# A change to a kernel

A Trainium2 kernel in raw Bass. Each change is traced through the code before it is run; then its result is given, and at the end why.

## The inputs

From the reference program:

~~~python
D_MODEL = 1024
BATCH = 1
SEQ = 256
DEPTH = 2
DEC_BATCH = 8
DEC_SEQ = 4
PAST_LEN = 256
PAGE_SIZE = 128
HEAD_DIM = 64
H_A = 8
H_B = 8
KV_B = 2
G_B = H_B // KV_B
H_IDX = 8
D_IDX = 64
MOBA_BLOCK = 256
MOBA_TOPK = 3
DSA_TOPK = 256
NUM_BUCKETS = 32
MAX_DISTANCE = 128
D_CONV = D_MODEL
CONV_W = 3
N_GROUPS = 4
EXPERTS_PER_GROUP = 8
N_EXPERTS = N_GROUPS * EXPERTS_PER_GROUP
EXPERT_TOPK = 2
D_EXPERT = D_MODEL // 2
EXPERT_ROWS = 128
MOBA_Q_CHUNK = 32
DSA_Q_CHUNK = 128
LN_EPS = 1e-5
N_ATTN_LAYERS = (DEPTH + 1) // 2
N_CONV_LAYERS = DEPTH // 2
ATTN_COLS = (H_A * HEAD_DIM, H_A * HEAD_DIM, H_A * HEAD_DIM,
             H_B * HEAD_DIM, KV_B * HEAD_DIM, KV_B * HEAD_DIM,
             H_IDX * D_IDX, D_IDX, H_IDX)
ATTN_SPLITS = tuple(int(s) for s in np.cumsum(ATTN_COLS)[:-1])
ATTN_IN = sum(ATTN_COLS)
ATTN_OUT = (H_A + H_B) * HEAD_DIM
kernel_name = 'hybrid_moba_dsa_shortconv_hmoe_step'
F32 = jnp.float32
~~~

The reference program's inputs, by name, type and shape:

~~~text
x_prompt: float32 [1, 256, 1024]
x_sample: float32 [8, 4, 1024]
cache_k_a: float32 [1, 20, 128, 8, 64]
cache_v_a: float32 [1, 20, 128, 8, 64]
cache_k_b: float32 [1, 20, 128, 2, 64]
cache_v_b: float32 [1, 20, 128, 2, 64]
cache_k_idx: float32 [1, 20, 128, 64]
state_conv: float32 [1, 8, 2, 1024]
page_table: int32 [8, 2]
rel_bias: float32 [32, 16]
w_attn_in: float32 [1, 1024, 2888]
w_attn_out: float32 [1, 1024, 1024]
w_conv_in: float32 [1, 1024, 3072]
conv_w: float32 [1, 3, 1024]
w_conv_out: float32 [1, 1024, 1024]
w_router_group: float32 [2, 1024, 4]
b_router_group: float32 [2, 4]
w_router_expert: float32 [2, 1024, 32]
b_router_expert: float32 [2, 32]
w_exp_gate: float32 [2, 32, 1024, 512]
w_exp_up: float32 [2, 32, 1024, 512]
w_exp_down: float32 [2, 32, 512, 1024]
ln_g: float32 [2, 2, 1024]
ln_b: float32 [2, 2, 1024]
~~~

## The kernel

This version passes the check below. Parts that the changes do not touch are left out, as marked.

~~~python
import math
from contextlib import ExitStack
import numpy as np
import concourse.bass as bass
from concourse import mybir
F32 = mybir.dt.float32
I32 = mybir.dt.int32
U32 = mybir.dt.uint32
ALU = mybir.AluOpType
ACT = mybir.ActivationFunctionType
AX = mybir.AxisListType
D = 1024
DC = D // 128
SEQ = 256
DEC_B, DEC_T = 8, 4
# ... lines 16 to 21 stand in the diff
PAST, PAGE = 256, 128
N_PAGES = PAST // PAGE
NK_S = PAST + DEC_T
HD, HA, HB, KVB, HI = 64, 8, 8, 2, 8
# ... lines 26 to 33 left out
NEG, TAKEN = -1e30, -3e38
ATTN_IN = 2888
NE, NG, EPG, FE = 32, 4, 8, 512
FC = FE // 128
CAP = 64
PASSES = -(-NTOK // CAP)
SLOTS = PASSES * NE * CAP
# ... lines 41 to 82 left out
def build(nc, t, stage=99):
    with ExitStack() as ctx:
        build_in(nc, t, ctx, stage)
def build_in(nc, t, ctx, stage):
    def sem(name):
        return ctx.enter_context(nc.semaphore(name))
    TOTAL = 53200
    mem = ctx.enter_context(nc.sbuf_tensor("mem", [128, TOTAL], F32))
    def region(lo, hi):
        at = [lo]
        def take(*dims):
# ... lines 94 to 96 left out
            assert at[0] <= hi, (lo, hi, at[0])
# ... lines 98 to 100 left out
                a = a.rearrange("p (" + " ".join(names) + ") -> p " + " ".join(names), **sizes)
            return a
# ... lines 103 to 109 stand in the diff
    XT = common(DC, NTOK)
    LNP = common(2, D)
    WR = common(DEPTH, DC, NG + NE)
    RBI = common(DEPTH, NG + NE)
    SLOTI, SLOTM, TOKI, IDXI, IDXC, FLAG = common(6), common(6), common(3), common(NE // 2), common(4), common(2)
# ... lines 115 to 122 stand in the diff
    WG = [s[:, 0:4096].rearrange("p (c f) -> p c f", c=DC) for s in slots]
    WU = [s[:, 4096:8192].rearrange("p (c f) -> p c f", c=DC) for s in slots]
    WD = [s[:, 8192:12288].rearrange("p (c n) -> p c n", c=FC) for s in slots]
    slot0 = region(S0, S0 + SLOT)
    WOUT, V, KTOK = slot0(DC, D), slot0(3, 648), slot0(3, 704)
# ... lines 128 to 130 left out
    QKVT, BM = att_rest(19, NTOK), att_rest(17, 256)
    PB, COMB = att_rest(5, 256), att_rest(4, 256)
    YT = XT
# ... lines 134 to 146 left out
    MX, SUM, RIN = work(32), work(32), work(32)
# ... lines 148 to 154 left out
    YG = region(WORK, S0)(4, D)
    WC = [slots[2 * (k // 3)][:, 4096 * (k % 3):4096 * (k % 3 + 1)].rearrange("p (c n) -> p c n", c=DC) for k in range(6)]
    WCO = region(S0 + SLOT, TOTAL)(DC, D)
    ULT = region(S0 + SLOT + 8192, TOTAL)(D)
    cv = region(WORK, S0)
    ZT, UB, HSB, CB = cv(DC, NTOK), cv(2, SEQ + 2 + DEC_B * 6), cv(2, NTOK), cv(2, NTOK)
    behind_yg = region(WORK + 4 * D, S0)
    SCW, SCT, UL = behind_yg(D), behind_yg(DC, 19), behind_yg(DC, 18)
    bank = [ctx.enter_context(nc.psum_tensor(f"bank{i}", [128, 512], F32)) for i in range(8)]
    table_d = nc.dram_tensor("bias_table", [128, 17, TABLE_W], F32).ap()
    xrows_d = [nc.dram_tensor(f"x_rows{i}", [NTOK, D], F32).ap() for i in range(DEPTH)]
# ... lines 166 to 168 left out
    ld_const, ld_x, ld_small, ld_rb, ld_ln, ld_pt, ld_wout = (sem("ld_" + n) for n in ("const", "x", "small", "rb", "ln", "pt", "wout"))
    ld_win = [sem(f"ld_win{k}") for k in range(3)]
    st_rows, st_out, st_tab, ld_bias, ld_state = (sem(n) for n in ("st_rows", "st_out", "st_tab", "ld_bias", "ld_state"))
    act_own, dve_own, pool_own = sem("act_own"), sem("dve_own"), sem("pool_own")
    rb_zero, rb_set, tab_psum, tab_sb = (sem(n) for n in ("rb_zero", "rb_set", "tab_psum", "tab_sb"))
    xT_psum, xT_evac, proj_psum, proj_evac = (sem(n) for n in ("xT_psum", "xT_evac", "proj_psum", "proj_evac"))
# ... lines 175 to 185 left out
    op_psum, op_added, ln_stat, ln_rstd, ln_done = (sem(n) for n in ("op_psum", "op_added", "ln_stat", "ln_rstd", "ln_done"))
    ro_psum, ro_top, ro_exp, ro_hot, ro_rank, ro_slot = (sem("ro_" + n) for n in ("psum", "top", "exp", "hot", "rank", "slot"))
    st_x, zero_set, st_zero, scattered, ld_tok, tok_f, tok_T, tok_idx = (
        sem(n) for n in ("st_x", "zero_set", "st_zero", "scattered", "ld_tok", "tok_f", "tok_T", "tok_idx"))
# ... lines 190 to 196 left out
    ygath = [sem(f"ygath{k}") for k in range(4)]
    y_used, pe_passed, pool_passed = sem("y_used"), sem("pe_passed"), sem("pool_passed")
    ld_wc = [sem(f"ld_wc{k}") for k in range(2)]
    cv_in_T, cv_in, cv_psum, cv_h, cv_u, cv_z, cv_lT, cv_lsb = (
# ... lines 201 to 204 left out
        def link(ins):
            n[0] += 1
            ins.then_inc(own, 1)
            eng.wait_ge(own, n[0])
        return link
    def wait(eng, s, value):
        if isinstance(value, int) and value <= 0:
            return
        eng.wait_ge(s, value)
# ... lines 214 to 219 left out
        before = sum(1 for e in range(layer * NE) if slot_of(0, e) == slot_of(layer, u))
# ... lines 221 to 224 left out
        before = layer * sum(1 for q in range(NE // 2) if q % 3 == v % 3)
        return 16 * (before + i + 1)
    def ygath_count(layer, j):
        return 16 * (layer * (2 if j % 4 < 2 else 1) + j // 4 + 1)
    AHEAD, NP, NSB = 3, 5, 4
    S_BANKS = (0, 1, 6, 7)
    tiled = "(t p) n -> p t n"
# ... lines 232 to 235 left out
    def _(sp):
# ... lines 237 to 241 left out
        for k, (lo, n) in enumerate(W_BLOCKS):
# ... lines 243 to 268 left out
        for caches, buf, ld in ((k_caches, KRAW, ld_k), (v_caches, VRAW, ld_v)):
# ... lines 270 to 283 left out
        def load_expert(layer, i, u, free=None):
            e, k = number(i, u), slot_of(layer, u)
            if free is not None:
                wait(sp, gu_psum, free)
            sp.dma_start(WG[k], t["w_exp_gate"][layer, e].rearrange("(p c) f -> p c f", c=DC)).then_inc(ld_wg[k], 16)
            sp.dma_start(WU[k], t["w_exp_up"][layer, e].rearrange("(p c) f -> p c f", c=DC)).then_inc(ld_wu[k], 16)
            if free is not None:
                wait(sp, dn_psum, free)
            sp.dma_start(WD[k], t["w_exp_down"][layer, e].rearrange("(c p) n -> p c n", p=128)).then_inc(ld_wd[k], 16)
# ... lines 293 to 301 stand in the diff
            with sp.Fori(1, NE // 6) as i:
                for u in range(6):
# ... lines 304 to 329 left out
        def load_conv(half):
            for part in range(3):
                lo = part * D + half * 512
# ... lines 333 to 339 left out
        sp.wait_ge(ln_done, 6)
        load_ln(2)
        sp.dma_start(WCO, t["w_conv_out"][0].rearrange("(c p) n -> p c n", p=128)).then_inc(ld_wout, 16)
# ... lines 343 to 346 left out
        sp.wait_ge(cv_lsb, 1)
        sp.dma_start(t["new_conv_prompt"].rearrange("l b t d -> (l b t) d"), ULT[0:2, :]).then_inc(st_out, 16)
        sp.dma_start(t["new_conv_sample"].rearrange("l b t d -> (l b t) d"), ULT[2:18, :]).then_inc(st_out, 16)
# ... lines 350 to 359 stand in the diff
        nc.gpsimd.memset(ZERO.bitcast(I32), NTOK).then_inc(zero_set, 1)
        nc.gpsimd.memset(NEGH, -0.5).then_inc(zero_set, 1)
        pool.wait_ge(zero_set, 2)
        for layer in range(DEPTH):
            pool.dma_start(slot_tok_d[layer].rearrange("(p n) o -> p (n o)", p=128), ZERO.bitcast(I32)).then_inc(st_zero, 16)
        pool.wait_ge(proj_evac, len(PROJ))
        for u in range(2 * HB):
# ... lines 367 to 371 left out
            wait(pool, att_scored, 2 * HA + u - 3)
            nc.gpsimd.tensor_tensor(COMB[:, u % 4, 0:n], BM[:, h, 256 - n:256] if qt == 0 else BM[:, h, 0:n],
                                    SELM[:, qt, 0:n], ALU.add).then_inc(comb_ready, 1)
        for b in range(DEC_B):
            lo = SEQ + DEC_T * b
            wait(pool, smp_S, b - 1)
            nc.gpsimd.tensor_copy(KTB[b % 2][:, 0:4, PAST:NK_S], QKVT[:, KA:KA + 4, lo:lo + DEC_T])
            nc.gpsimd.tensor_copy(KTB[b % 2][:, 4, PAST:NK_S], QKVT[:, KB, lo:lo + DEC_T])
# ... lines 380 to 393 stand in the diff
                pool.wait_ge(zero_set, 3)
            for i, (_, n) in enumerate(TILES):
                for k in range(2):
                    pool.indirect_dma_start(
                        out=slot_tok_d[layer], out_offset=bass.IndirectOffsetOnAxis(ap=SLOTI[0:n, 2 * i + k:2 * i + k + 1].bitcast(I32), axis=0),
                        in_=TOKI[0:n, i:i + 1].bitcast(I32), in_offset=None).then_inc(scattered, 16)
            pool.wait_ge(scattered, 96 * (layer + 1))
# ... lines 401 to 407 stand in the diff
                wait(pool, xg_T, base // 2 + q - 2)
                nc.gpsimd.tensor_copy(IDXC[0:2 * CAP, v:v + 1].bitcast(I32), IDXI[0:2 * CAP, bass.ds(q, 1)].bitcast(I32)).then_inc(idx_cur, 1)
                pool.wait_ge(idx_cur, base // 2 + q + 1)
                pool.sem_inc(pool_passed, 1)
                pool.indirect_dma_start(
                    out=XG[0:2 * CAP, v, :], out_offset=None, in_=xrows_d[layer],
                    in_offset=bass.IndirectOffsetOnAxis(ap=IDXC[0:2 * CAP, v:v + 1].bitcast(I32), axis=0),
                    bounds_check=NTOK - 1, oob_is_err=False).then_inc(gath[v], 16)
# ... lines 416 to 424 left out
            with pool.If(full > 0):
                with pool.Fori(1, PASSES) as r:
                    with pool.Fori(0, NE) as e:
                        n = (r - 1) * NE + e
                        pool.wait_ge(s["T"], n)
                        pool.dma_start(IDXC[0:CAP, 0:1].bitcast(I32), slot_tok_d[layer][bass.ds((r * NE + e) * CAP, CAP)]).then_inc(s["tok"], 16)
                        pool.wait_ge(s["tok"], 16 * (n + 1))
                        pool.sem_inc(pool_passed, 1)
                        pool.indirect_dma_start(
                            out=XG[0:CAP, 0, :], out_offset=None, in_=xrows_d[layer],
                            in_offset=bass.IndirectOffsetOnAxis(ap=IDXC[0:CAP, 0:1].bitcast(I32), axis=0),
                            bounds_check=NTOK - 1, oob_is_err=False).then_inc(s["gath"], 16)
                pool.wait_ge(s["st"], 16 * n_more)
            with pool.Else():
                pool.nop()
# ... lines 440 to 459 stand in the diff
        if stage < 6:
            return
        experts(0)
        if stage < 8:
            return
        rstd(2)
        experts(1)
    @block.scalar
    def _(act):
        link = linker(act, act_own)
        def copy(out, in_):
            return nc.scalar.copy(out, in_)
# ... lines 472 to 476 left out
        for i in range(DEPTH):
            act.dma_start(WR[:, i, :, 0:NG], t["w_router_group"][i].rearrange("(c p) n -> p c n", p=128)).then_inc(ld_small, 16)
            act.dma_start(WR[:, i, :, NG:NG + NE], t["w_router_expert"][i].rearrange("(c p) n -> p c n", p=128)).then_inc(ld_small, 16)
            act.dma_start(RBI[:, i, 0:NG], t["b_router_group"][i].partition_broadcast(128)).then_inc(ld_small, 16)
            act.dma_start(RBI[:, i, NG:NG + NE], t["b_router_expert"][i].partition_broadcast(128)).then_inc(ld_small, 16)
        def load_biases():
            act.wait_ge(st_tab, 16)
            def skew(offset, dims):
                return bass.AP(tensor=table_d.tensor, offset=offset, ap=dims)
            pitch = 17 * TABLE_W
            act.dma_start(BM, skew(DIST0 - 128, [[pitch - 1, 128], [TABLE_W, 17], [1, 256]])).then_inc(ld_bias, 16)
            for q in range(4):
                for g in range(2):
# ... lines 490 to 499 stand in the diff
        act.dma_start(table_d.rearrange("p h n -> h p n"), TAB[0:17, :].unsqueeze(1).to_broadcast([17, 128, TABLE_W])).then_inc(st_tab, 16)
        evac_xT(0)
        for g, (_, _, n, chunk, tile, col) in enumerate(PROJ):
# ... lines 503 to 506 left out
            if chunk is None:
                rows = TILES[tile][1]
                copy(V[0:rows, tile, col:col + n], src[0:rows, 0:n]).then_inc(proj_evac, 1)
# ... lines 510 to 523 left out
        def exps(u):
            n = 128 * (u % 2 + 1)
            act.wait_ge(att_scored, u + 1)
            nc.scalar.activation(PB[:, u % NP, 0:n], PB[:, u % NP, 0:n], ACT.Exp, bias=MX[:, u:u + 1], scale=-1.0,
                                 accum_out=SUM[:, u:u + 1]).then_inc(att_exp, 1)
# ... lines 529 to 557 left out
        for j in range(4):
            act.wait_ge(smp_scored, j + 1)
            nc.scalar.activation(PS4[:, j, :], PS4[:, j, :], ACT.Exp, bias=SMX[:, j:j + 1],
                                 accum_out=SSUM[:, j:j + 1]).then_inc(smp_exp, 1)
        for j in range(4):
            act.wait_ge(smp_T, j + 1)
            copy(PT[:, j, :, :], bank[j % 4][:, 0:384].rearrange("p (a b) -> p a b", b=128)).then_inc(smp_Tevac, 1)
        act.wait_ge(smp_yT, 1)
        copy(YT[:, :, SEQ:NTOK], bank[0][:, 0:DC * NS].rearrange("p (c n) -> p c n", c=DC)).then_inc(smp_y, 1)
        if stage < 6:
# ... lines 568 to 580 stand in the diff
            def gathered(i, v):
                Q = base // 2 + 3 * i + v
                act.wait_ge(xg_T, Q + 1)
                wait(act, gu_psum, 2 * Q - 4)
                for half in range(2):
                    last = copy(XGT[v][:, 4 * half:4 * half + 4, :],
# ... lines 587 to 617 left out
            with act.If(full > 0):
                with act.Fori(1, PASSES) as r:
                    with act.Fori(0, NE) as e:
                        n = (r - 1) * NE + e
                        act.wait_ge(s["T"], n + 1)
                        copy(XGT[0][:, :, 0:CAP], bank[0][:, 0:DC * CAP].rearrange("p (c n) -> p c n", c=DC)).then_inc(s["Tevac"], 1)
# ... lines 624 to 627 left out
                        copy(YO[0:2 * CAP, 0, :], bank[6][0:2 * CAP, :]).then_inc(s["y"], 1)
                        act.wait_ge(s["y"], n + 1)
                        store(n * CAP, ymore_d[layer], YO[0:2 * CAP, 0, :], s["st"])
# ... lines 631 to 645 stand in the diff
            wait(act, cv_u, j - 1)
            copy(HSB[:, k, :], bank[3 * k][:, 0:NTOK]).then_inc(cv_h, 1)
# ... lines 648 to 654 stand in the diff
        link = linker(dve, dve_own)
        V_ = nc.vector
        V_.memset(RB[0:33, :], 0.0).then_inc(rb_set, 1)
        dve.wait_ge(rb_set, 1)
        V_.memset(RB[32:33, :], NEG).then_inc(rb_zero, 1)
        for g in range(6):
# ... lines 661 to 663 left out
            lo, cols = (0, 512) if part == 0 else (512, 192)
            V_.tensor_copy(KTOK[0:n, i, lo:lo + cols], bank[g % 4][0:n, 0:cols]).then_inc(ktok_evac, 1)
# ... lines 666 to 686 left out
        def score(u):
# ... lines 688 to 691 left out
            if h < HA:
                bias = BM[:, h, 128:256] if qt == 0 else BM[:, h, :]
            else:
                dve.wait_ge(comb_ready, u - 2 * HA + 1)
                bias = COMB[:, u % 4, 0:n]
# ... lines 697 to 745 left out
        for j in range(4):
# ... lines 747 to 750 left out
            V_.tensor_tensor(PN[:, j, :].rearrange("p (b q) -> p b q", b=DEC_B),
                             PS4[:, j, PAST:NK_S].unsqueeze(1).to_broadcast([128, DEC_B, DEC_T]),
                             NEW[:, 32 * g:32 * g + 32].rearrange("p (b q) -> p b q", b=DEC_B), ALU.mult).then_inc(smp_p, 1)
        mask = HM.unsqueeze(2).to_broadcast([128, 8, HD])
        for g in range(2):
            dve.wait_ge(smp_O, g + 1)
            V_.tensor_tensor(OM[:, 0, g, :].rearrange("p (h d) -> p h d", h=HA),
                             bank[4 + g][:, :].rearrange("p (h d) -> p h d", h=HA), mask, ALU.mult)
            for kv in range(KVB):
                heads = slice(HB // KVB * kv, HB // KVB * (kv + 1))
                last = V_.tensor_tensor(OM[:, 1, g, :].rearrange("p (h d) -> p h d", h=HB)[:, heads, :],
                                        bank[6 + g][:, HD * kv:HD * kv + HD].unsqueeze(1).to_broadcast([128, HB // KVB, HD]),
                                        mask[:, heads, :], ALU.mult)
# ... lines 764 to 839 stand in the diff
            V_.tensor_copy(IDXI[0:2 * CAP, :].bitcast(I32), bank[6][0:2 * CAP, 0:NE // 2]).then_inc(tok_idx, 1)
        def experts(layer):
            base = NE * layer
            def hidden(i, u):
# ... lines 844 to 846 left out
                V_.tensor_tensor(h, h, bank[2 + k][CAP:2 * CAP, :], ALU.mult).then_inc(h_done, 1)
                dve.wait_ge(ht_T, E + 1)
                wait(dve, dn_psum, E - 1)
# ... lines 850 to 859 left out
            with dve.If(full > 0):
                with dve.Fori(1, PASSES) as r:
                    with dve.Fori(0, NE) as e:
                        n = (r - 1) * NE + e
                        dve.wait_ge(s["silu"], n + 1)
                        V_.tensor_tensor(HID[CAP:2 * CAP, 0, :], HID[CAP:2 * CAP, 0, :], bank[2][CAP:2 * CAP, :], ALU.mult).then_inc(s["h"], 1)
                        dve.wait_ge(s["hT"], n + 1)
                        V_.tensor_copy(HT[:, 0, :, :], bank[4][:, 0:FC * CAP].rearrange("p (f n) -> p f n", f=FC)).then_inc(s["hTe"], 1)
# ... lines 868 to 885 stand in the diff
        experts(0)
        if stage < 8:
# ... lines 888 to 890 left out
        dve.wait_ge(cv_in, 1)
        for j in range(DC):
# ... lines 893 to 900 left out
            V_.tensor_tensor(us[:, :, 2:6], HSB[:, k, SEQ:NTOK].rearrange("p (b q) -> p b q", b=DEC_B),
                             gate_c[:, SEQ:NTOK].rearrange("p (b q) -> p b q", b=DEC_B), ALU.mult).then_inc(cv_u, 1)
            dve.wait_ge(cv_u, j + 1)
            w = [SCT[:, j, 16 + i:17 + i] for i in range(3)]
            V_.tensor_copy(UL[:, j, 0:2], up[:, SEQ:SEQ + 2])
            V_.tensor_copy(UL[:, j, 2:18].rearrange("p (b w) -> p b w", b=DEC_B), us[:, :, 4:6])
            link(V_.tensor_scalar(cp, up[:, 0:SEQ], w[0], None, ALU.mult))
            link(V_.tensor_scalar(cs, us[:, :, 0:4], w[0], None, ALU.mult))
            for i in (1, 2):
# ... lines 910 to 916 stand in the diff
    def _(pe):
        mm = nc.tensor.matmul
        def tr(out, in_, n):
            return nc.tensor.transpose(out, in_, ID[0:n, 0:n] if n is not None else ID[CAP:2 * CAP, CAP:2 * CAP])
# ... lines 921 to 935 stand in the diff
                pe.wait_ge(ld_win[load % 3], 16 * (load // 3 + 1))
            wait(pe, proj_evac, g - 3)
            w = WIN[load % 3][:, :, lo:lo + n]
            out = bank[4 + g % 4]
            for c in range(DC):
                if chunk is None:
                    tok, rows = TILES[tile]
# ... lines 943 to 983 left out
        def values(u):
# ... lines 985 to 988 left out
            col = 64 * h if h < HA else 512 + 64 * ((h - HA) // (HB // KVB))
# ... lines 990 to 1009 left out
        for b in range(DEC_B):
# ... lines 1011 to 1027 left out
            rows = slice(32 * (b % 4), 32 * (b % 4) + 32)
# ... lines 1029 to 1047 left out
        for g in range(2):
            pe.wait_ge(ld_v[g], 16 * 4 * 4)
            for mixer, (lo, n) in enumerate(((0, 512), (512, 128))):
                for kt in range(3):
                    for r in range(4):
                        b, rows = 4 * g + r, slice(32 * r, 32 * r + 32)
# ... lines 1054 to 1058 left out
        for c in range(DC):
            for g in range(2):
                last = mm(bank[0][:, NS * c:NS * c + NS], OM[:, c // 4, g, 128 * (c % 4):128 * (c % 4) + 128],
                          PAT[:, 32 * g:32 * g + 32], start=g == 0, stop=g == 1)
# ... lines 1063 to 1100 stand in the diff
        def experts(layer):
            base = NE * layer
# ... lines 1103 to 1179 left out
                pe.wait_ge(s["st"], 16 * n_more)
            with pe.Else():
# ... lines 1182 to 1201 stand in the diff
                pe.wait_ge(ld_wc[half], 48)
            wait(pe, cv_z, j - 1)
            for part in range(3):
                w = WC[3 * half + part]
# ... lines 1206 to 1210 left out
        pe.wait_ge(cv_in, 1)
        for c in range(DC):
# ... lines 1213 to 1220 stand in the diff
        "w_router_expert", "b_router_expert", "w_exp_gate", "w_exp_up", "w_exp_down", "ln_g", "ln_b"]
_OUTS = [("y_prompt", (1, SEQ, D)), ("y_sample", (DEC_B, DEC_T, D)),
         ("new_k_a_prompt", (1, 1, SEQ, HA, HD)), ("new_v_a_prompt", (1, 1, SEQ, HA, HD)),
         ("new_k_b_prompt", (1, 1, SEQ, KVB, HD)), ("new_v_b_prompt", (1, 1, SEQ, KVB, HD)),
         ("new_k_idx_prompt", (1, 1, SEQ, HD)), ("new_conv_prompt", (1, 1, 2, D)),
# ... lines 1226 to 1243 left out
~~~

## The check

Each version is built for the chip and then run in the instruction-level simulator with its race detector on. The run must end, and the outputs must be finite and agree with the reference within bounds. A version can fail by a data race, a semaphore race, a deadlock, NaN or inf, wrong values, a read of memory that it has not written, or a refusal by the build. The simulator fills memory that was never written with NaN and refuses most reads of bytes that still belong to an earlier tile.

## Change 1, to the kernel above

~~~diff
--- before.py
+++ after.py
@@ -16,6 +16,7 @@
 NS = DEC_B * DEC_T
 NTOK = SEQ + NS
 TILES = [(0, 128), (128, 128), (256, NS)]
+STEPS = (2, 0, 1)
 DEPTH = 2
 ALPHA = (2 * DEPTH) ** 0.25
 EPS = 1e-5
@@ -103,7 +104,7 @@
         return take
     SLOT = 3 * DC * FE
     S0 = TOTAL - 3 * SLOT
-    WORK = 9350
+    WORK = 9390
     common = region(0, WORK)
     CST = common(C_STAY)
     X = common(3, D)
@@ -115,8 +116,9 @@
     ZERO = common(SLOTS // 128)
     NEGH, L8, GT, GATE, EF, RK, QQ, SLOTF = common(1), common(8), common(6), common(6), common(6), common(6), common(6), common(6)
     TOP8, GIX, EIX, GSUM, RR, DEN = common(8), common(8), common(8), common(3), common(3), common(3)
-    HOT, HOTK, LG, PEN, RANKT, TKI, TKF = common(3, NE), common(6, NE), common(NG + NE), common(NG), common(NE), common(2 * CAP), common(2 * CAP)
+    HOT, HOTK, LG, PEN, RANKT, TKI, TKF = common(3, NE), common(6, NE), common(NG + NE), common(NG), common(2, NE), common(2 * CAP), common(2 * CAP)
     STATS, MV, VE, RSTD = common(12), common(3, 2), common(3), common(3)
+    XT_BANKS, LG_BANKS, RK_BANKS = (5, 6), (4, 0, 2), (7, 1, 3)
     ID, TRI, ONE = CST[:, C_ID:C_ID + 128], CST[:, C_TRI:C_TRI + 128], CST[:, C_ONE:C_ONE + 128]
     IOTA = CST[:, C_IOTA:C_IOTA + NE]
     slots = [mem[:, S0 + k * SLOT:S0 + (k + 1) * SLOT] for k in range(3)]
@@ -293,9 +295,10 @@
         def experts(layer):
             base = NE * layer
             load_expert(layer, 0, 2)
-            sp.wait_ge(ln_done, 6 * layer + 3)
-            sp.dma_start(xrows_d[layer][0:SEQ].rearrange(tiled, p=128), X[:, 0:2, :]).then_inc(st_x, 16)
-            sp.dma_start(xrows_d[layer][SEQ:NTOK], X[0:NS, 2, :]).then_inc(st_x, 16)
+            for j, i in enumerate(STEPS):
+                lo, n = TILES[i]
+                sp.wait_ge(ln_done, 6 * layer + j + 1)
+                sp.dma_start(xrows_d[layer][lo:lo + n], X[0:n, i, :]).then_inc(st_x, 16)
             load_ln(2 * layer + 1)
             for u in (3, 4, 5):
                 load_expert(layer, 0, u, base + u - 2)
@@ -350,10 +353,12 @@
         sp.wait_ge(st_out, 32)
         sp.wait_ge(op_psum, 6)
         experts(1)
-        sp.wait_ge(ln_done, 12)
-        sp.dma_start(t["y_prompt"][0].rearrange("(t p) d -> p t d", p=128), X[:, 0:2, :]).then_inc(st_out, 16)
-        sp.dma_start(t["y_sample"].rearrange("b t d -> (b t) d"), X[0:NS, 2, :]).then_inc(st_out, 16)
-        sp.wait_ge(st_out, 64)
+        for j, i in enumerate(STEPS):
+            lo, n = TILES[i]
+            sp.wait_ge(ln_done, 9 + j + 1)
+            out = t["y_prompt"][0, lo:lo + n] if n == 128 else t["y_sample"].rearrange("b t d -> (b t) d")
+            sp.dma_start(out, X[0:n, i, :]).then_inc(st_out, 16)
+        sp.wait_ge(st_out, 80)
     @block.gpsimd
     def _(pool):
         link = linker(pool, pool_own)
@@ -380,14 +385,14 @@
             nc.gpsimd.tensor_copy(KTB[b % 2][0:64, 5, PAST:NK_S], QKVT[0:64, KI, lo:lo + DEC_T]).then_inc(k_new, 1)
         if stage < 5:
             return
-        def rstd(k, tiles=range(3)):
-            for i in tiles:
+        def rstd(k):
+            for j, i in enumerate(STEPS):
                 n = TILES[i][1]
-                pool.wait_ge(ln_stat, 3 * k + i + 1)
+                pool.wait_ge(ln_stat, 3 * k + j + 1)
                 nc.gpsimd.tensor_tensor(RSTD[0:n, i:i + 1], VE[0:n, i:i + 1], NEGH[0:n], ALU.pow).then_inc(ln_rstd, 1)
         def experts(layer):
             base = NE * layer
-            pool.wait_ge(ro_slot, 2 * layer + 2)
+            pool.wait_ge(ro_slot, 2 * layer + 1)
             pool.wait_ge(st_zero, 16 * DEPTH)
             if layer == 0:
                 nc.gpsimd.iota(TOKI.bitcast(I32), pattern=[[128, 3]], base=0, channel_multiplier=1).then_inc(zero_set, 1)
@@ -401,7 +406,7 @@
             pool.dma_start(TKI[0:NE // 2, :].bitcast(I32), slot_tok_d[layer][0:NE * CAP].rearrange("(e j) o -> e (j o)", e=NE // 2)).then_inc(ld_tok, 16)
             nc.gpsimd.memset(XG, 0.0).then_inc(xg_zero, 1)
             pool.wait_ge(tok_idx, layer + 1)
-            pool.wait_ge(st_x, 32 * (layer + 1))
+            pool.wait_ge(st_x, 48 * (layer + 1))
             pool.wait_ge(xg_zero, layer + 1)
             def gather(i, v):
                 q = 3 * i + v
@@ -440,20 +445,21 @@
             for k in range(2):
                 pool.wait_ge(st_y[k], 16 * (NE // 2) * (layer + 1))
             for j in range(6):
-                n = TILES[j // 2][1]
+                i = STEPS[j // 2]
+                n, col = TILES[i][1], 2 * i + j % 2
                 if j >= 4:
                     pool.wait_ge(y_used, 6 * layer + j - 3)
                 with pool.If(full > 0):
                     pool.indirect_dma_start(
                         out=YG[0:n, j % 4, :], out_offset=None, in_=ymore_d[layer],
-                        in_offset=bass.IndirectOffsetOnAxis(ap=SLOTM[0:n, j:j + 1].bitcast(I32), axis=0),
+                        in_offset=bass.IndirectOffsetOnAxis(ap=SLOTM[0:n, col:col + 1].bitcast(I32), axis=0),
                         bounds_check=SLOTS - NE * CAP - 1, oob_is_err=False).then_inc(s["more"], 16)
                     pool.wait_ge(s["more"], 16 * (j + 1))
                 with pool.Else():
                     pool.nop()
                 pool.indirect_dma_start(
                     out=YG[0:n, j % 4, :], out_offset=None, in_=yslot_d[layer],
-                    in_offset=bass.IndirectOffsetOnAxis(ap=SLOTI[0:n, j:j + 1].bitcast(I32), axis=0),
+                    in_offset=bass.IndirectOffsetOnAxis(ap=SLOTI[0:n, col:col + 1].bitcast(I32), axis=0),
                     bounds_check=NE * CAP - 1, oob_is_err=False).then_inc(ygath[j % 4], 16)
             rstd(2 * layer + 1)
         rstd(0)
@@ -490,10 +496,22 @@
                     act.dma_start(SBIAS[32 * q:32 * q + 32, g, :],
                                   skew(DIST0 - PAST + 8 * g * TABLE_W, [[TABLE_W, 8], [pitch - 1, 4], [1, NK_S]])).then_inc(ld_bias, 16)
             act.dma_start(SMASK[0:NS, :], skew(DIST0 - PAST + 16 * TABLE_W, [[4 * pitch, 8], [pitch - 1, 4], [1, NK_S]])).then_inc(ld_bias, 16)
-        def evac_xT(k):
-            for c in range(DC):
-                act.wait_ge(xT_psum, DC * k + c + 1)
-                copy(XT[:, c, :], bank[c % 4][:, 0:NTOK]).then_inc(xT_evac, 1)
+        def evac_xT(k, steps=range(3)):
+            for j in steps:
+                lo, n = TILES[STEPS[j]]
+                for half in range(2):
+                    act.wait_ge(xT_psum, 6 * k + 2 * j + half + 1)
+                    copy(XT[:, 4 * half:4 * half + 4, lo:lo + n],
+                         bank[XT_BANKS[half]][:, :].rearrange("p (c n) -> p c n", c=4)[:, :, 0:n]).then_inc(xT_evac, 1)
+        def route(layer):
+            for j, i in enumerate(STEPS):
+                evac_xT(2 * layer + 1, [j])
+                m, n = 3 * layer + j, TILES[i][1]
+                act.wait_ge(ro_top, 2 * m + 1)
+                nc.scalar.activation(L8[0:n, 0:NG], L8[0:n, 0:NG], ACT.Exp, bias=GT[0:n, 0:1],
+                                     accum_out=GSUM[0:n, i:i + 1]).then_inc(ro_exp, 1)
+                act.wait_ge(ro_top, 2 * m + 2)
+                nc.scalar.activation(RR[0:n, i:i + 1], TOP8[0:n, 1:2], ACT.Exp, bias=GT[0:n, 1:2]).then_inc(ro_exp, 1)
         act.wait_ge(tab_psum, 1)
         copy(TAB[0:17, :], bank[7][0:17, 0:TABLE_W]).then_inc(tab_sb, 1)
         act.wait_ge(tab_sb, 1)
@@ -568,13 +586,6 @@
             return
         def experts(layer):
             base = NE * layer
-            for i in range(3):
-                act.wait_ge(ro_top, 2 * (3 * layer + i) + 1)
-                nc.scalar.activation(L8[0:TILES[i][1], 0:NG], L8[0:TILES[i][1], 0:NG], ACT.Exp, bias=GT[0:TILES[i][1], 0:1],
-                                     accum_out=GSUM[0:TILES[i][1], i:i + 1]).then_inc(ro_exp, 1)
-                act.wait_ge(ro_top, 2 * (3 * layer + i) + 2)
-                nc.scalar.activation(RR[0:TILES[i][1], i:i + 1], TOP8[0:TILES[i][1], 1:2], ACT.Exp,
-                                     bias=GT[0:TILES[i][1], 1:2]).then_inc(ro_exp, 1)
             def store(row0, table, y, done):
                 return act.dma_start(table[bass.ds(row0, CAP)].rearrange("j (h n) -> h j n", h=2),
                                      y).then_inc(done, 16)
@@ -631,15 +642,15 @@
                 act.wait_ge(s["st"], 16 * n_more)
             with act.Else():
                 act.nop()
-        evac_xT(1)
+        route(0)
         experts(0)
         if stage < 8:
             return
         act.dma_start(SCW[0:16, :], t["state_conv"].rearrange("l b w d -> (l b w) d")).then_inc(ld_state, 16)
         act.dma_start(SCW[16:19, :], t["conv_w"][0]).then_inc(ld_state, 16)
+        act.wait_ge(cv_in_T, 1)
+        copy(SCT, bank[7][:, 0:DC * 19].rearrange("p (c n) -> p c n", c=DC)).then_inc(cv_in, 1)
         evac_xT(2)
-        act.wait_ge(cv_in_T, 1)
-        copy(SCT, bank[6][:, 0:DC * 19].rearrange("p (c n) -> p c n", c=DC)).then_inc(cv_in, 1)
         for j in range(DC):
             k = j % 2
             act.wait_ge(cv_psum, 3 * j + 1)
@@ -648,7 +659,7 @@
         act.wait_ge(cv_lT, 1)
         copy(ULT[0:18, 0:512], bank[6][0:18, :])
         copy(ULT[0:18, 512:D], bank[7][0:18, :]).then_inc(cv_lsb, 1)
-        evac_xT(3)
+        route(1)
         experts(1)
     @block.vector
     def _(dve):
@@ -764,76 +775,92 @@
             last.then_inc(smp_cut, 1)
         if stage < 5:
             return
-        def norm_rows(k, i):
+        def norm_rows(k, j):
+            i = STEPS[j]
             n = TILES[i][1]
             x = X[0:n, i, :]
             V_.bn_stats(STATS[0:n, 0:6], X[0:n, i, 0:512])
             link(V_.bn_stats(STATS[0:n, 6:12], X[0:n, i, 512:D]))
             link(V_.bn_aggr(MV[0:n, i, :], STATS[0:n, :]))
             V_.tensor_scalar(VE[0:n, i:i + 1], MV[0:n, i, 1:2], EPS, None, ALU.add).then_inc(ln_stat, 1)
-            dve.wait_ge(ln_rstd, 3 * k + i + 1)
-            link(V_.tensor_scalar(x, x, MV[0:n, i, 0:1], RSTD[0:n, i:i + 1], ALU.subtract, ALU.mult))
             dve.wait_ge(ld_ln, 32 * (k + 1))
-            link(V_.tensor_tensor(x, x, LNP[0:n, 0, :], ALU.mult))
-            V_.tensor_tensor(x, x, LNP[0:n, 1, :], ALU.add).then_inc(ln_done, 1)
-        def mixed(k, first):
+            link(V_.scalar_tensor_tensor(x, x, MV[0:n, i, 0:1], LNP[0:n, 0, :], ALU.subtract, ALU.mult))
+            dve.wait_ge(ln_rstd, 3 * k + j + 1)
+            V_.scalar_tensor_tensor(x, x, RSTD[0:n, i:i + 1], LNP[0:n, 1, :], ALU.mult, ALU.add).then_inc(ln_done, 1)
+        def mixed(layer, j):
+            i = STEPS[j]
+            n = TILES[i][1]
+            dve.wait_ge(op_psum, 3 * layer + j + 1)
+            parts = ([bank[2 * i + half][:, :] for half in range(2)] if n == 128
+                     else [bank[4][NS * r:NS * r + NS, 0:D // 4] for r in range(4)])
+            for r, y in enumerate(parts):
+                w = D // len(parts)
+                x = X[0:n, i, w * r:w * r + w]
+                last = V_.scalar_tensor_tensor(x, x, ALPHA, y, ALU.mult, ALU.add)
+            link(last)
+            norm_rows(2 * layer, j)
+        def choose(layer, j):
+            i, m = STEPS[j], 3 * layer + j
+            n = TILES[i][1]
+            if j > 0:
+                dve.wait_ge(ro_exp, 2 * m)
+            dve.wait_ge(ro_psum, m + 1)
+            link(V_.tensor_tensor(LG[0:n, :], bank[LG_BANKS[j]][0:n, 0:NG + NE], RBI[0:n, layer, :], ALU.add))
+            link(V_.tensor_copy(L8[0:n, 0:NG], LG[0:n, 0:NG]))
+            link(V_.max(TOP8[0:n, :], L8[0:n, :]))
+            link(V_.max_index(GIX[0:n, :].bitcast(U32), TOP8[0:n, :], L8[0:n, :]))
+            V_.tensor_scalar(GT[0:n, 0:1], TOP8[0:n, 0:1], -1.0, None, ALU.mult).then_inc(ro_top, 1)
+            link(V_.tensor_copy(GT[0:n, 2:3], GIX[0:n, 0:1].bitcast(U32)))
+            link(V_.tensor_scalar(PEN[0:n, :], IOTA[0:n, 0:NG], GT[0:n, 2:3], None, ALU.is_equal))
+            link(V_.tensor_scalar(PEN[0:n, :], PEN[0:n, :], -1.0, -NEG, ALU.add, ALU.mult))
+            le = LG[0:n, NG:NG + NE]
+            link(V_.tensor_tensor(le.rearrange("p (g e) -> p g e", g=NG), le.rearrange("p (g e) -> p g e", g=NG),
+                                  PEN[0:n, :].unsqueeze(2).to_broadcast([n, NG, EPG]), ALU.add))
+            link(V_.max(TOP8[0:n, :], le))
+            link(V_.max_index(EIX[0:n, :].bitcast(U32), TOP8[0:n, :], le))
+            V_.tensor_scalar(GT[0:n, 1:2], TOP8[0:n, 0:1], -1.0, None, ALU.mult).then_inc(ro_top, 1)
+            link(V_.tensor_copy(EF[0:n, 2 * i:2 * i + 2], EIX[0:n, 0:2].bitcast(U32)))
+            for k in range(2):
+                link(V_.tensor_scalar(HOTK[0:n, 2 * i + k, :], IOTA[0:n, :], EF[0:n, 2 * i + k:2 * i + k + 1], None, ALU.is_equal))
+            V_.tensor_tensor(HOT[0:n, i, :], HOTK[0:n, 2 * i, :], HOTK[0:n, 2 * i + 1, :], ALU.add).then_inc(ro_hot, 1)
+        def rank(layer, j):
+            i = STEPS[j]
+            n = TILES[i][1]
+            dve.wait_ge(ro_rank, 3 * layer + j + 1)
+            link(V_.tensor_tensor(RANKT[0:n], bank[RK_BANKS[j]][0:n, 0:NE].unsqueeze(1).to_broadcast([n, 2, NE]),
+                                  HOTK[0:n, 2 * i:2 * i + 2, :], ALU.mult))
+            link(V_.tensor_reduce(RK[0:n, 2 * i:2 * i + 2], RANKT[0:n], AX.X, ALU.add))
+        def route(layer):
+            for buf, value in ((L8, NEG), (RK, 0.0), (EF, 0.0), (QQ, 0.0)):
+                last = V_.memset(buf, value)
+            link(last)
+            dve.wait_ge(ld_small, 8 * 16)
+            mixed(layer, 0)
+            mixed(layer, 1)
+            choose(layer, 0)
+            choose(layer, 1)
+            rank(layer, 0)
+            mixed(layer, 2)
+            choose(layer, 2)
+            rank(layer, 1)
+            rank(layer, 2)
+            link(V_.scalar_tensor_tensor(SLOTF, EF, float(CAP), RK, ALU.mult, ALU.add))
+            for r in range(1, PASSES):
+                link(V_.scalar_tensor_tensor(QQ, RK, float(r * CAP), QQ, ALU.is_ge, ALU.add))
+            link(V_.scalar_tensor_tensor(SLOTF, QQ, float(NE * CAP - CAP), SLOTF, ALU.mult, ALU.add))
+            V_.tensor_copy(SLOTI.bitcast(I32), SLOTF).then_inc(ro_slot, 1)
+            link(V_.tensor_scalar(QQ, RK, float(CAP), -float(SLOTS + NE * CAP), ALU.is_lt, ALU.mult))
+            link(V_.tensor_scalar(QQ, QQ, -1.0, -float(NE * CAP), ALU.mult, ALU.add))
+            link(V_.tensor_tensor(SLOTF, SLOTF, QQ, ALU.add))
+            V_.tensor_copy(SLOTM.bitcast(I32), SLOTF)
+            link(V_.tensor_reduce(GT[0:1, 3:4], bank[RK_BANKS[2]][0:1, NE:2 * NE], AX.X, ALU.max))
+            link(V_.tensor_scalar(GT[0:1, 4:5], GT[0:1, 3:4], float(CAP), None, ALU.is_gt))
+            V_.tensor_copy(FLAG[0:1, layer:layer + 1].bitcast(I32), GT[0:1, 4:5]).then_inc(ro_slot, 1)
+            dve.wait_ge(ro_exp, 6 * (layer + 1))
             for i, (_, n) in enumerate(TILES):
-                dve.wait_ge(op_psum, first + i + 1)
-                parts = ([bank[2 * i + half][:, :] for half in range(2)] if n == 128
-                         else [bank[4][NS * r:NS * r + NS, 0:D // 4] for r in range(4)])
-                for r, y in enumerate(parts):
-                    w = D // len(parts)
-                    x = X[0:n, i, w * r:w * r + w]
-                    last = V_.scalar_tensor_tensor(x, x, ALPHA, y, ALU.mult, ALU.add)
-                link(last)
-                norm_rows(k, i)
-        def route(layer):
-            link(V_.memset(L8, NEG))
-            link(V_.memset(RK, 0.0))
-            link(V_.memset(EF, 0.0))
-            dve.wait_ge(ld_small, 8 * 16)
-            for i, (_, n) in enumerate(TILES):
-                m = 3 * layer + i
-                dve.wait_ge(ro_psum, m + 1)
-                link(V_.tensor_tensor(LG[0:n, :], bank[4 + i][0:n, 0:NG + NE], RBI[0:n, layer, :], ALU.add))
-                link(V_.tensor_copy(L8[0:n, 0:NG], LG[0:n, 0:NG]))
-                link(V_.max(TOP8[0:n, :], L8[0:n, :]))
-                link(V_.max_index(GIX[0:n, :].bitcast(U32), TOP8[0:n, :], L8[0:n, :]))
-                V_.tensor_scalar(GT[0:n, 0:1], TOP8[0:n, 0:1], -1.0, None, ALU.mult).then_inc(ro_top, 1)
-                link(V_.tensor_copy(GT[0:n, 2:3], GIX[0:n, 0:1].bitcast(U32)))
-                link(V_.tensor_scalar(PEN[0:n, :], IOTA[0:n, 0:NG], GT[0:n, 2:3], None, ALU.is_equal))
-                link(V_.tensor_scalar(PEN[0:n, :], PEN[0:n, :], -1.0, -NEG, ALU.add, ALU.mult))
-                le = LG[0:n, NG:NG + NE]
-                link(V_.tensor_tensor(le.rearrange("p (g e) -> p g e", g=NG), le.rearrange("p (g e) -> p g e", g=NG),
-                                      PEN[0:n, :].unsqueeze(2).to_broadcast([n, NG, EPG]), ALU.add))
-                link(V_.max(TOP8[0:n, :], le))
-                link(V_.max_index(EIX[0:n, :].bitcast(U32), TOP8[0:n, :], le))
-                V_.tensor_scalar(GT[0:n, 1:2], TOP8[0:n, 0:1], -1.0, None, ALU.mult).then_inc(ro_top, 1)
-                link(V_.tensor_copy(EF[0:n, 2 * i:2 * i + 2], EIX[0:n, 0:2].bitcast(U32)))
-                for k in range(2):
-                    link(V_.tensor_scalar(HOTK[0:n, 2 * i + k, :], IOTA[0:n, :], EF[0:n, 2 * i + k:2 * i + k + 1], None, ALU.is_equal))
-                V_.tensor_tensor(HOT[0:n, i, :], HOTK[0:n, 2 * i, :], HOTK[0:n, 2 * i + 1, :], ALU.add).then_inc(ro_hot, 1)
-                dve.wait_ge(ro_exp, 2 * m + 2)
                 link(V_.tensor_scalar(DEN[0:n, i:i + 1], RR[0:n, i:i + 1], 1.0, GSUM[0:n, i:i + 1], ALU.add, ALU.mult))
                 link(V_.reciprocal(GATE[0:n, 2 * i:2 * i + 1], DEN[0:n, i:i + 1]))
                 link(V_.tensor_tensor(GATE[0:n, 2 * i + 1:2 * i + 2], GATE[0:n, 2 * i:2 * i + 1], RR[0:n, i:i + 1], ALU.mult))
-            dve.wait_ge(ro_rank, 4 * layer + 4)
-            for i, (_, n) in enumerate(TILES):
-                for k in range(2):
-                    link(V_.tensor_tensor(RANKT[0:n, :], bank[7][0:n, 32 * i:32 * i + 32], HOTK[0:n, 2 * i + k, :], ALU.mult))
-                    link(V_.tensor_reduce(RK[0:n, 2 * i + k:2 * i + k + 1], RANKT[0:n, :], AX.X, ALU.add))
-            link(V_.scalar_tensor_tensor(SLOTF, EF, float(CAP), RK, ALU.mult, ALU.add))
-            for r in range(1, PASSES):
-                link(V_.tensor_scalar(QQ, RK, float(r * CAP), float(NE * CAP - CAP), ALU.is_ge, ALU.mult))
-                link(V_.tensor_tensor(SLOTF, SLOTF, QQ, ALU.add))
-            link(V_.tensor_copy(SLOTI.bitcast(I32), SLOTF))
-            link(V_.tensor_scalar(QQ, RK, float(CAP), -float(SLOTS + NE * CAP), ALU.is_lt, ALU.mult))
-            link(V_.tensor_scalar(QQ, QQ, -1.0, -float(NE * CAP), ALU.mult, ALU.add))
-            link(V_.tensor_tensor(SLOTF, SLOTF, QQ, ALU.add))
-            V_.tensor_copy(SLOTM.bitcast(I32), SLOTF).then_inc(ro_slot, 1)
-            link(V_.tensor_reduce(GT[0:1, 3:4], bank[7][0:1, 96:128], AX.X, ALU.max))
-            link(V_.tensor_scalar(GT[0:1, 4:5], GT[0:1, 3:4], float(CAP), None, ALU.is_gt))
-            V_.tensor_copy(FLAG[0:1, layer:layer + 1].bitcast(I32), GT[0:1, 4:5]).then_inc(ro_slot, 1)
             dve.wait_ge(ld_tok, 16 * (layer + 1))
             V_.tensor_copy(TKF[0:NE // 2, :], TKI[0:NE // 2, :].bitcast(I32)).then_inc(tok_f, 1)
             dve.wait_ge(tok_T, layer + 1)
@@ -868,18 +895,18 @@
                 dve.wait_ge(s["st"], 16 * n_more)
             with dve.Else():
                 dve.nop()
-            for i, (_, n) in enumerate(TILES):
-                x, y0, y1 = X[0:n, i, :], YG[0:n, 2 * i % 4, :], YG[0:n, 2 * i % 4 + 1, :]
-                done = 6 * layer + 2 * i
-                dve.wait_ge(ygath[2 * i % 4], ygath_count(layer, 2 * i))
+            for j, i in enumerate(STEPS):
+                n = TILES[i][1]
+                x, y0, y1 = X[0:n, i, :], YG[0:n, 2 * j % 4, :], YG[0:n, 2 * j % 4 + 1, :]
+                done = 6 * layer + 2 * j
+                dve.wait_ge(ygath[2 * j % 4], ygath_count(layer, 2 * j))
                 link(V_.tensor_scalar(y0, y0, GATE[0:n, 2 * i:2 * i + 1], None, ALU.mult))
-                dve.wait_ge(ygath[2 * i % 4 + 1], ygath_count(layer, 2 * i + 1))
+                dve.wait_ge(ygath[2 * j % 4 + 1], ygath_count(layer, 2 * j + 1))
                 V_.scalar_tensor_tensor(y1, y1, GATE[0:n, 2 * i + 1:2 * i + 2], y0, ALU.mult, ALU.add).then_inc(y_used, 1)
                 dve.wait_ge(y_used, done + 1)
                 V_.scalar_tensor_tensor(x, x, ALPHA, y1, ALU.mult, ALU.add).then_inc(y_used, 1)
                 dve.wait_ge(y_used, done + 2)
-                norm_rows(2 * layer + 1, i)
-        mixed(0, 0)
+                norm_rows(2 * layer + 1, j)
         if stage < 6:
             return
         route(0)
@@ -910,7 +937,6 @@
                 link(V_.scalar_tensor_tensor(cp, up[:, i:i + SEQ], w[i], cp, ALU.mult, ALU.add))
                 link(V_.scalar_tensor_tensor(cs, us[:, :, i:i + 4], w[i], cs, ALU.mult, ALU.add))
             V_.tensor_tensor(ZT[:, j, :], CB[:, k, :], bank[3 * k + 1][:, 0:NTOK], ALU.mult).then_inc(cv_z, 1)
-        mixed(2, 3)
         route(1)
         experts(1)
     @block.tensor
@@ -921,15 +947,19 @@
         pe.wait_ge(ld_const, 32)
         pe.wait_ge(ld_rb, 16)
         mm(bank[7][0:17, 0:TABLE_W], RB[0:33, :], OH[0:33, :], start=True, stop=True).then_inc(tab_psum, 1)
-        def transpose_x(k):
-            for c in range(DC):
-                wait(pe, xT_evac, DC * k + c - 3)
-                for lo, n in TILES:
-                    last = tr(bank[c % 4][:, lo:lo + n], X[0:n, lo // 128, 128 * c:128 * c + 128], n)
-                last.then_inc(xT_psum, 1)
+        def transpose_x(k, steps=range(3)):
+            for j in steps:
+                i = STEPS[j]
+                n = TILES[i][1]
+                for half in range(2):
+                    m = 6 * k + 2 * j + half
+                    wait(pe, xT_evac, m - 1)
+                    for c in range(4):
+                        last = tr(bank[XT_BANKS[half]][:, 128 * c:128 * c + n], X[0:n, i, 128 * (4 * half + c):128 * (4 * half + c + 1)], n)
+                    last.then_inc(xT_psum, 1)
         pe.wait_ge(ld_x, 32)
         transpose_x(0)
-        pe.wait_ge(xT_evac, DC)
+        pe.wait_ge(xT_evac, 6)
         pe.wait_ge(tab_sb, 1)
         for g, (load, lo, n, chunk, tile, _) in enumerate(PROJ):
             if g == 0 or PROJ[g - 1][0] != load:
@@ -1063,38 +1093,55 @@
         last.then_inc(smp_yT, 1)
         if stage < 5:
             return
-        def project(feat, w):
-            for i, (lo, n) in enumerate(TILES):
-                if n == NS:
-                    for c in range(DC):
-                        for r in range(4):
-                            last = mm(bank[4][NS * r:NS * r + NS, 0:D // 4], feat[:, c, lo:lo + n],
-                                      w[:, c, D // 4 * r:D // 4 * (r + 1)], start=c == 0, stop=c == DC - 1)
-                    last.then_inc(op_psum, 1)
-                    continue
-                for half in range(2):
-                    for c in range(DC):
-                        last = mm(bank[2 * i + half][0:n, :], feat[:, c, lo:lo + n], w[:, c, 512 * half:512 * half + 512],
-                                  start=c == 0, stop=c == DC - 1)
+        def project_small(feat, w):
+            lo = TILES[2][0]
+            for c in range(DC):
+                for r in range(4):
+                    last = mm(bank[4][NS * r:NS * r + NS, 0:D // 4], feat[:, c, lo:lo + NS],
+                              w[:, c, D // 4 * r:D // 4 * (r + 1)], start=c == 0, stop=c == DC - 1)
+            last.then_inc(op_psum, 1)
+        def project(i, half, feat, w):
+            lo, n = TILES[i]
+            for c in range(DC):
+                last = mm(bank[2 * i + half][0:n, :], feat[:, c, lo:lo + n], w[:, c, 512 * half:512 * half + 512],
+                          start=c == 0, stop=c == DC - 1)
+            if half == 1:
                 last.then_inc(op_psum, 1)
-        def route(layer):
-            k = 2 * layer + 1
-            pe.wait_ge(ln_done, 6 * layer + 3)
-            transpose_x(k)
-            pe.wait_ge(xT_evac, DC * (k + 1))
+        def logits(layer, j):
+            k, (lo, n) = 2 * layer + 1, TILES[STEPS[j]]
+            pe.wait_ge(ln_done, 6 * layer + j + 1)
+            transpose_x(k, [j])
+            pe.wait_ge(xT_evac, 6 * k + 2 * j + 2)
+            for c in range(DC):
+                last = mm(bank[LG_BANKS[j]][0:n, 0:NG + NE], XT[:, c, lo:lo + n], WR[:, layer, c, :], start=c == 0, stop=c == DC - 1)
+            last.then_inc(ro_psum, 1)
+        def ranks(layer, j):
+            pe.wait_ge(ro_hot, 3 * layer + j + 1)
+            out, (_, n) = bank[RK_BANKS[j]], TILES[STEPS[j]]
+            for q in range(j):
+                rows = TILES[STEPS[q]][1]
+                mm(out[0:n, 0:NE], ONE[0:rows, 0:n], HOT[0:rows, STEPS[q], :], start=q == 0, stop=False)
+            last = mm(out[0:n, 0:NE], TRI[0:n, 0:n], HOT[0:n, STEPS[j], :], start=j == 0, stop=True)
+            if j == 2:
+                for q in range(3):
+                    rows = TILES[STEPS[q]][1]
+                    last = mm(out[0:1, NE:2 * NE], ONE[0:rows, 0:1], HOT[0:rows, STEPS[q], :], start=q == 0, stop=q == 2)
+            last.then_inc(ro_rank, 1)
+        def mix_and_route(layer, feat, w):
+            project_small(feat, w)
+            project(0, 0, feat, w)
+            project(0, 1, feat, w)
             pe.wait_ge(ld_small, 8 * 16)
-            for i, (lo, n) in enumerate(TILES):
-                for c in range(DC):
-                    last = mm(bank[4 + i][0:n, 0:NG + NE], XT[:, c, lo:lo + n], WR[:, layer, c, :], start=c == 0, stop=c == DC - 1)
-                last.then_inc(ro_psum, 1)
-            for i, (_, n) in enumerate(TILES):
-                pe.wait_ge(ro_hot, 3 * layer + i + 1)
-                for j in range(i):
-                    mm(bank[7][0:n, 32 * i:32 * i + 32], ONE[:, 0:n], HOT[:, j, :], start=j == 0, stop=False)
-                mm(bank[7][0:n, 32 * i:32 * i + 32], TRI[0:n, 0:n], HOT[0:n, i, :], start=i == 0, stop=True).then_inc(ro_rank, 1)
-            for i, (_, n) in enumerate(TILES):
-                last = mm(bank[7][0:1, 96:128], ONE[0:n, 0:1], HOT[0:n, i, :], start=i == 0, stop=i == 2)
-            last.then_inc(ro_rank, 1)
+            if layer == 1:
+                pe.wait_ge(cv_lsb, 1)
+            logits(layer, 0)
+            project(1, 0, feat, w)
+            logits(layer, 1)
+            ranks(layer, 0)
+            project(1, 1, feat, w)
+            logits(layer, 2)
+            ranks(layer, 1)
+            ranks(layer, 2)
             pe.wait_ge(tok_f, layer + 1)
             tr(bank[6][0:2 * CAP, 0:NE // 2], TKF[0:NE // 2, :], NE // 2).then_inc(tok_T, 1)
             pe.wait_ge(tok_idx, layer + 1)
@@ -1182,20 +1229,18 @@
                 pe.nop()
         pe.wait_ge(smp_y, 1)
         pe.wait_ge(ld_wout, 16)
-        project(YT, WOUT)
-        if stage < 6:
-            return
-        route(0)
+        mix_and_route(0, YT, WOUT)
         experts(0)
         if stage < 8:
             return
-        pe.wait_ge(ln_done, 6)
-        transpose_x(2)
         pe.wait_ge(ld_state, 32)
         for c in range(DC):
-            last = tr(bank[6][:, 19 * c:19 * c + 19], SCW[0:19, 128 * c:128 * c + 128], 19)
+            last = tr(bank[7][:, 19 * c:19 * c + 19], SCW[0:19, 128 * c:128 * c + 128], 19)
         last.then_inc(cv_in_T, 1)
-        pe.wait_ge(xT_evac, 3 * DC)
+        for j in range(3):
+            pe.wait_ge(ln_done, 3 + j + 1)
+            transpose_x(2, [j])
+        pe.wait_ge(xT_evac, 18)
         for j in range(DC):
             half = j // 4
             if j % 4 == 0:
@@ -1213,8 +1258,7 @@
             last = tr(bank[6 + c // 4][0:18, 128 * (c % 4):128 * (c % 4) + 128], UL[:, c, :], 128)
         last.then_inc(cv_lT, 1)
         pe.wait_ge(ld_wout, 32)
-        project(ZT, WCO)
-        route(1)
+        mix_and_route(1, ZT, WCO)
         experts(1)
 _INS = ["x_prompt", "x_sample", "cache_k_a", "cache_v_a", "cache_k_b", "cache_v_b", "cache_k_idx", "state_conv", "page_table",
         "rel_bias", "w_attn_in", "w_attn_out", "w_conv_in", "conv_w", "w_conv_out", "w_router_group", "b_router_group",
~~~

### Trace

1. Hunks, in order.
   - `STEPS = (2, 0, 1)`; `WORK` 9350 to 9390; `RANKT` 32 to 64 words; bank tuples (5,6), (4,0,2), (7,1,3).
   - SP: three `xrows_d` stores on `st_x`; final stores per step on `st_out`.
   - Pool: `rstd` by step, `ro_slot` wait 2l+1, `st_x` 48, gathers indexed by `col`.
   - ACT: `evac_xT` by tile half; `route` holds the exps; `SCT` read from bank 7, earlier.
   - DVE: fused norm, `mixed`/`choose`/`rank` by step, `QQ` accumulated, gates late, combine by step.
   - PE: `transpose_x` by tile half, split projection, `logits`, `ranks`, `mix_and_route`, conv-state transpose into bank 7.

2. Space. Common grows 32 words and its limit 40. The regions from `WORK` to `S0` = 53200-36864 = 16336 shrink to 6946 words. Conv: 2304+612+576+576 = 4068, under the 4096 before `SCW`; then 1024+152+144 ends at 5416. The attention and expert layouts and `C_STAY` are left out, so those totals cannot be formed.

3. Stores. Layer 0 waits `ln_done` 1, 2, 3 for tiles 2, 0, 1; the last wait, 3, also protects LNP before `load_ln(1)`. `st_x` totals 48 and 96, matching 48*(layer+1). The end waits 10, 11, 12; 32+48 = 80. Each wait is for a full total, so several DMAs sharing a semaphore do no harm.

4. Norm. (x-mean)*g, then *rstd+b, equals the old formula. `ln_stat` at k, j is 3k+j+1 on both sides. The second operation waits for `ln_rstd`, and `link` orders its read of x. `LNP` is read after `ld_ln` 32(k+1).

5. Can the transposes overwrite a bank too soon? k=0: m=0..5, `wait(pe, xT_evac, m - 1)`: m=2 waits 1 (bank 5 evacuated), m=5 waits 4. k=1 starts at m=6 and waits 5, already met by the 6 of k=0. k=2, j=2, half 1: m=17 waits 16; total 18. ACT reads only `0:n` of each 128-column block, which is what the transposes wrote.

6. `YT = XT`, and evacuation now runs between projections. Step 0 writes columns 256:288 after `project_small` read them; `project(1,*)` reads 128:256. Step 1 writes 0:128, after `project(0,0)` and `project(0,1)`. Step 2 writes 128:256 only after `project(1,1)`, since its transposes follow on PE, whose matmuls complete in order (the Trainium skill, TensorE page). Disjoint where concurrent.

7. Banks. Tile 2 results sit in bank 4, tile 0 in 0 and 1, tile 1 in 2 and 3. Logits of step 0 go to bank 4 after `ln_done` 1, step 1 to bank 0 after 2, step 2 to bank 2 after 3. Ranks use 7, then 1 (tile 0 consumed), then 3 (tile 1 consumed). While DVE reads 4 or 0, PE writes 2, 3, 5, 6, 7. The Trainium skill's PSUM page says two engines on one bank and quadrant collide; none of these pairs coincide. Layer 1 keeps bank 6/7 reads of `ULT` safe with `pe.wait_ge(cv_lsb, 1)`.

8. Deadlock walk, layer 0. PE: small (op 1), tile 0 (op 2), logits 0. DVE: mixed 0, mixed 1, then choose 0; both op counts precede logits 0. ACT: evac 0, exps after `ro_top` 1 and 2, then evac 1. PE logits 1 waits for `xT_evac` 10, supplied after ACT's step 0 exps, which need only choose 0. DVE choose 1 waits `ro_exp` 2. Ranks 0 waits `ro_hot` 1; DVE rank 0 gets `ro_rank` 1; PE `project(1,1)` gives op 3; mixed 2, logits 2, choose 2 at `ro_exp` 4; ranks 1, 2 give `ro_rank` 3. Layer 1 adds 3 to op, rank and hot, and 6 to exps. No cycle here. One new dependence: `project(1,1)` now needs norm 0, so SP must issue `load_ln(0)` before any wait for op 3; that line is left out. For layer 1, `load_ln(2)` is printed before the `op_psum` 6 wait.

9. Shared scratch. `L8`, `GT`, `TOP8` are rewritten by choose j after `ro_exp` 2m, when both exps of the earlier step are done. For j=0 of layer 1 the earlier `dve.wait_ge(ro_exp, 6 * (layer + 1))` covers it. `LG` and `PEN` readers are linked. `RANKT[0:n]` is (n,2,32), reduced along X into two `RK` columns; one PSUM input only, legal for VectorE.

10. Ranks values. Step 0 is TRI on 32 rows; step 1 adds ONE over those 32; step 2 adds 32 and 128. Order differs, yet each token in an expert gets a unique rank. Totals go to columns 32:64 of bank 3 after the rank group ended, so the bit clear by `start` hurts no open group; DVE reads `NE:2 * NE`. `QQ` starts at 0 and counts thresholds passed; SLOTF gains QQ*(2048-64), as before.

11. Does Pool's smaller `ro_slot` wait expose SLOTM or FLAG? Scatters use only SLOTI, whose copy carries the first increment. SLOTM and FLAG are written earlier on DVE than linked gate operations and IDXI, and Pool waits `tok_idx` before gathering. The FLAG read stands in left-out lines after that. VectorE is strict FIFO, so completion of the later writer covers them.

12. Combine. Gather j=4 reuses slot 0 after `y_used` 6l+1, j=5 slot 1 after 6l+2. Step j uses slots 2j%4 and the next, counts by `ygath_count(layer, 2j)`. `col` is 4,5,0,1,2,3, matching GATE columns 2i, 2i+1. Rows 32:128 of slots 0 and 1 are first filled by the 128-row gathers of step 2.

13. Bank 7 at conv start no longer waits `ln_done` 6. PE waits `ld_state` 32. ACT issues those DMAs after its expert code, whose stores need YO written and hence the down-product bank read; the printed overflow form waits `s["y"]` before `store`. The main-loop lines are left out. `SCT` is also written earlier, at WORK+5120..5272; whether a YO store in flight shares those words cannot be seen, though the adjacent `SCW` was already written at this point. The conv matmuls wait `xT_evac` 18, hence `ln_done` 6, so ZT and HSB cannot hit YG.

14. Weighing. No printed line fails. Remaining exposure is in unseen placement: `load_ln(0)`, the YO layout against `SCT`, and region sizes. The riskiest visible access is the XT/YT overlap, closed by the disjoint columns and by `project(1, 1, feat, w)` standing before `logits(layer, 2)`. The forecast is a pass.

Verdict before the run: it passes the check (chance of passing: 80 in 100).

### Result

The version passed the check.

## Why change 1 passed

A near version failed with a data race:

~~~text
PsumBankConflict: PSUM bank conflict (core 0): Activation READ(bank6) and the earlier PE WRITE(bank6) both use PSUM bank 6, partitions 0-31, and nothing orders them: the earlier instruction is PE instruction #1807 and engine Activation is only synchronized with PE instructions through #1799.
Prior Instruction I-6145 :  PE Matmult out=[dt.float32@bank6_set+133:[[512, 128], [1, 19]]] in=[dt.float32@mem_set:[[53200, 19], [1, 19]], dt.float32@mem_set+14382:[[53200, 19], [1, 128]]] start_tensor_calc=True stop_tensor_calc=True is_transpose=True tile_size=(32, 128) tile_position=(0, 0)  update:S[cv_in_T]++1
[cut]
~~~

From that version to this one:

~~~diff
--- before.py
+++ after.py
@@ -649,7 +649,7 @@
         act.dma_start(SCW[0:16, :], t["state_conv"].rearrange("l b w d -> (l b w) d")).then_inc(ld_state, 16)
         act.dma_start(SCW[16:19, :], t["conv_w"][0]).then_inc(ld_state, 16)
+        act.wait_ge(cv_in_T, 1)
+        copy(SCT, bank[7][:, 0:DC * 19].rearrange("p (c n) -> p c n", c=DC)).then_inc(cv_in, 1)
         evac_xT(2)
-        act.wait_ge(cv_in_T, 1)
-        copy(SCT, bank[6][:, 0:DC * 19].rearrange("p (c n) -> p c n", c=DC)).then_inc(cv_in, 1)
         for j in range(DC):
             k = j % 2
@@ -1133,4 +1133,6 @@
             project(0, 1, feat, w)
             pe.wait_ge(ld_small, 8 * 16)
+            if layer == 1:
+                pe.wait_ge(cv_lsb, 1)
             logits(layer, 0)
             project(1, 0, feat, w)
@@ -1232,11 +1234,11 @@
         if stage < 8:
             return
+        pe.wait_ge(ld_state, 32)
+        for c in range(DC):
+            last = tr(bank[7][:, 19 * c:19 * c + 19], SCW[0:19, 128 * c:128 * c + 128], 19)
+        last.then_inc(cv_in_T, 1)
         for j in range(3):
             pe.wait_ge(ln_done, 3 + j + 1)
             transpose_x(2, [j])
-        pe.wait_ge(ld_state, 32)
-        for c in range(DC):
-            last = tr(bank[6][:, 19 * c:19 * c + 19], SCW[0:19, 128 * c:128 * c + 128], 19)
-        last.then_inc(cv_in_T, 1)
         pe.wait_ge(xT_evac, 18)
         for j in range(DC):
~~~

The tightest place is PSUM at the start of the conv layer. `XT_BANKS` is (5, 6), so the last evacuation in `evac_xT(2)` reads bank 6. In the near version PE transposed the conv state into bank 6 right after `transpose_x(2, [j])`, without waiting for that read. The message names PE instruction #1807, whose update is `cv_in_T`, and says Activation is synchronized only through #1799. The difference of 8 is the eight state transposes, so #1799 is likely the last X transpose and the Activation read likely its evacuation. The near `pe.wait_ge(xT_evac, 18)` came only afterwards.

The passing version puts the state in bank 7 before the X transposes. ACT waits for `cv_in_T`, copies `SCT`, then evacuates X, so bank 6 holds only X halves there, and `wait(pe, xT_evac, m - 1)` guards their reuse.

Bank 6 is exposed a second time in layer 1. ACT reads banks 6 and 7 into `ULT`, and `logits(1, 0)` then transposes into bank 6. The old `xT_evac` counts are already met, so `pe.wait_ge(cv_lsb, 1)` orders it. The effect of removing that wait alone is not run.

The deciding rule, from the message and the PSUM skill page, is that two engines must be ordered by bank and quadrant, not by address.

On a chip. No chip run of this version is shown, and a pass in the simulator leaves that open.

The trace in hindsight. The forecast was right. A deciding step was 7: the `cv_lsb` wait. The reasons are partial: step 13 treats bank 7 only as losing a wait, and no step asks why the state left bank 6 or tests it against `evac_xT(2)`. Step 7 is false in "While DVE reads 4 or 0, PE writes 2, 3, 5, 6, 7": while `mixed(layer, 0)` reads bank 4, PE may also write banks 0 and 1 through `project(0, 0)` and `project(0, 1)`. The banks still differ. Steps 2, 8, 11 and 13 rested partly on left-out lines. The pass settles, for the simulator, the doubts about space, `load_ln(0)`, the FLAG read and a YO store against `SCT`.

To carry over. When a change moves transposes to other PSUM banks, list for each bank the last read by another engine before every new PE write, and find the wait that orders it, including the uses just before and after the rewritten block.
